# A change to a kernel

A Trainium2 kernel in raw Bass. Each change is traced through the code before it is run; then its result is given, and at the end why.

## The inputs

From the reference program:

~~~python
D_MODEL = 1024
BATCH = 1
SEQ = 1024
DEPTH = 1
DEC_BATCH = 8
DEC_SEQ = 8
PAST_LEN = 2048
PAGE_SIZE = 128
N_HEADS = 8
QK_NOPE = 64
QK_ROPE = 32
V_HEAD = 64
Q_LORA = 384
KV_LORA = 256
D_ATTN = N_HEADS * V_HEAD
D_CONV = D_MODEL // 2
CONV_WIDTH = 31
D_MIX = D_ATTN + D_CONV
D_IN = Q_LORA + KV_LORA + QK_ROPE + 2 * D_CONV
N_MEM = 256
X_HEADS = 4
X_HEAD_DIM = D_MODEL // X_HEADS
D_FF = 2816
FFN_CONV_WIDTH = 3
ROPE_THETA = 10000.0
EPS = 1e-6
Q_BLOCK = 128
NEG_INF = -1e30
ATTN_SCALE = (QK_NOPE + QK_ROPE) ** -0.5
X_SCALE = X_HEAD_DIM ** -0.5
kernel_name = 'hymba_mla_conformer_memxattn_convglu_step'
~~~

The reference program's inputs, by name, type and shape:

~~~text
x_prompt: float32 [1, 1024, 1024]
x_sample: float32 [8, 8, 1024]
cache_kv_latent: float32 [1, 160, 128, 256]
cache_k_rope: float32 [1, 160, 128, 32]
cache_mem_k: float32 [1, 8, 256, 4, 256]
cache_mem_v: float32 [1, 8, 256, 4, 256]
state_conv: float32 [1, 8, 30, 512]
state_ffn_conv: float32 [1, 8, 2, 2816]
page_table: int32 [8, 16]
mem_prompt: float32 [1, 256, 1024]
w_in: float32 [1, 1024, 1696]
g_q_a: float32 [1, 384]
w_q_b: float32 [1, 384, 768]
g_kv_a: float32 [1, 256]
w_uk: float32 [1, 256, 8, 64]
w_uv: float32 [1, 256, 8, 64]
w_dw: float32 [1, 31, 512]
b_dw: float32 [1, 512]
g_cln: float32 [1, 512]
b_cln: float32 [1, 512]
w_out: float32 [1, 1024, 1024]
g_mem: float32 [1, 1024]
w_xq: float32 [1, 1024, 1024]
w_xk: float32 [1, 1024, 1024]
w_xv: float32 [1, 1024, 1024]
w_xo: float32 [1, 1024, 1024]
w_up: float32 [1, 1024, 5632]
w_fdw: float32 [1, 3, 2816]
b_fdw: float32 [1, 2816]
w_down: float32 [1, 2816, 1024]
g_pre_mix: float32 [1, 1024]
g_post_mix: float32 [1, 1024]
g_pre_x: float32 [1, 1024]
g_post_x: float32 [1, 1024]
g_pre_ffn: float32 [1, 1024]
g_post_ffn: float32 [1, 1024]
~~~

## The kernel

This version passes the check below. Parts that the changes do not touch are left out, as marked.

~~~python
from contextlib import ExitStack
import concourse.bass as bass
from concourse import mybir
P = 128
F32 = mybir.dt.float32
F32R = mybir.dt.float32r
I32 = mybir.dt.int32
ALU = mybir.AluOpType
ACT = mybir.ActivationFunctionType
AX_X = mybir.AxisListType.X
D_MODEL, SEQ, DEC_B, DEC_S = 1024, 1024, 8, 8
PAST, PAGE = 2048, 128
HEADS, NOPE, ROPE, VH = 8, 64, 32, 64
Q_LORA, KV_LORA, D_CONV, CONV_W = 384, 256, 512, 31
XH, XD, N_MEM = 4, 256, 256
D_FF, FFN_W = 2816, 3
EPS = 1e-6
SAMPLE = DEC_B * DEC_S
T = SEQ + SAMPLE
KD = D_MODEL // P
KQ, KC, KU, KF = Q_LORA // P, KV_LORA // P, D_CONV // P, D_FF // P
PAGES = PAST // PAGE
PARTS = P // PAGES
PER_ROW = PAGE // PARTS
QT = SEQ // P
SCALE = float(NOPE + ROPE) ** -0.5
X_SCALE = float(XD) ** -0.5
CHUNKS = [(0, 512), (512, 512), (1024, SAMPLE)]
CPAD, FPAD = CONV_W - 1, FFN_W - 1
DOWN_F = 4
# ... lines 31 to 49 left out
    def sem(what):
        made.append(ctx.enter_context(nc.semaphore(f"{stage}_{what}")))
        return made[-1]
# ... lines 53 to 72 left out
def norm_stage(nc, K, name, src, n_k, width, gain, dst, dim, add_to=None, center=False, bias=None, func=None,
               store=None, split=None, prefetch=False):
    chunks = CHUNKS if width == T else [(0, width)]
    with ExitStack() as ctx:
# ... lines 77 to 81 left out
        sem = semaphores(nc, ctx, name)
        summed, mean_ready, centered = sem("summed"), sem("mean_ready"), sem("centered")
# ... lines 84 to 87 left out
        total = region(K.ps, 0)[:, 0:width]
# ... lines 89 to 200 left out
def accumulate(nc, K, out, slot, hi, lo, first=True, last=True, tiles=range(KD), chunks=CHUNKS):
# ... lines 202 to 208 left out
def linear_stage(nc, K, name, dst, n_f, halves, src=None, last=True):
    n = n_f // 2
    hi, lo = halves
    with ExitStack() as ctx:
        sem = semaphores(nc, ctx, name)
        copied = [sem(f"copied{s}") for s in range(2)]
# ... lines 215 to 267 left out
        sem = semaphores(nc, ctx, "glu")
# ... lines 269 to 315 left out
        sem = semaphores(nc, ctx, "rope")
# ... lines 317 to 350 left out
def value_stage(nc, K):
    with ExitStack() as ctx:
        sem = semaphores(nc, ctx, "value")
        wuv_full, summed, copied = (sem(w)
# ... lines 355 to 360 left out
        def _(pe):
            pe.wait_ge(wuv_full, 16)
            for t in range(QT):
                if t >= 4:
                    pe.wait_ge(copied, t - 3)
# ... lines 366 to 368 left out
                mm.then_inc(summed, 1)
        @block.scalar
        def _(act):
            for t in range(QT):
                act.wait_ge(summed, t + 1)
                nc.scalar.activation(K.v[:, t, :], K.ps[:, t % 4, :], ACT.Identity).then_inc(copied, 1)
def prompt_attention_stage(nc, K):
    with ExitStack() as ctx:
        def sb(what, shape):
            return ctx.enter_context(nc.sbuf_tensor(f"mla_{what}", shape, F32))
        sem = semaphores(nc, ctx, "mla")
# ... lines 380 to 386 left out
        prob = sb("prob", [P, 2, SEQ])
        prob_t = sb("prob_t", [P, 2, SEQ])
        top = sb("top", [P, QT])
        neg_top = sb("neg_top", [P, QT])
        den = sb("den", [P, QT])
        inv = sb("inv", [P, QT])
        w_full, proj_done, nope_ready, rope_parts, q_ready, ql_done, ql_copied = (
            sem(x) for x in ("w_full", "proj_done", "nope_ready", "rope_parts", "q_ready", "ql_done", "ql_copied"))
        scored, masked, top_found, top_ready, exped, turned, turned_copied, summed, inv_ready, normed = (
            sem(x) for x in ("scored", "masked", "top_found", "top_ready", "exped", "turned", "turned_copied",
# ... lines 397 to 400 left out
        turn = K.ps[:, 4:6, :].rearrange("p a b -> p (a b)")
        ql_acc = K.ps[:, 6, 0:KC * SAMPLE].rearrange("p (l t) -> p l t", l=KC)
        def score(i):
            return K.ps[:, 2 * (i % 2):2 * (i % 2) + 2, :].rearrange("p a b -> p (a b)")[:, 0:(i + 1) * P]
# ... lines 405 to 411 left out
        def _(pe):
            with pe.Fori(0, HEADS) as h:
                def scores(i):
                    if i >= 2:
                        pe.wait_ge(exped, h * QT + i - 1)
# ... lines 417 to 420 left out
                    mm.then_inc(scored, 1)
                pe.wait_ge(w_full, h * 16 + 16)
                pe.wait_ge(exped, h * QT)
# ... lines 424 to 435 left out
                pe.wait_ge(normed, h * QT)
# ... lines 437 to 443 left out
                for i in range(QT):
                    pe.wait_ge(exped, h * QT + i + 1)
# ... lines 446 to 450 left out
                    mm.then_inc(turned, 1)
# ... lines 452 to 454 left out
                    if i >= 2:
                        pe.wait_ge(normed, h * QT + i - 1)
# ... lines 457 to 459 left out
                    mm.then_inc(summed, 1)
        @block.scalar
        def _(act):
            with act.Fori(0, HEADS) as h:
                def exp(i):
                    act.wait_ge(top_ready, h * QT + i + 1)
                    nc.scalar.activation(prob[:, i % 2, 0:(i + 1) * P], score(i), ACT.Exp, bias=neg_top[:, i:i + 1],
                                         scale=SCALE, accum_out=den[:, i:i + 1]).then_inc(exped, 1)
                act.wait_ge(proj_done, h + 1)
                nc.scalar.activation(qh[0:NOPE, :], q_acc[0:NOPE, :], ACT.Identity).then_inc(nope_ready, 1)
                nc.scalar.activation(K.kh[0:NOPE, 0:SEQ], k_acc, ACT.Identity).then_inc(nope_ready, 1)
                exp(0)
                exp(1)
                for i in range(QT):
                    act.wait_ge(turned, h * QT + i + 1)
                    if i >= 2:
                        act.wait_ge(summed, h * QT + i - 1)
# ... lines 477 to 481 left out
        def _(dve):
            with dve.Fori(0, HEADS) as h:
                def find_top(i):
                    n = h * QT + i + 1
                    diag = score(i)[:, i * P:(i + 1) * P]
                    dve.wait_ge(scored, n)
                    nc.vector.tensor_tensor(diag, diag, K.causal[:, :], ALU.add).then_inc(masked, 1)
                    dve.wait_ge(masked, n)
                    nc.vector.tensor_reduce(top[:, i:i + 1], score(i), AX_X, ALU.max).then_inc(top_found, 1)
                    dve.wait_ge(top_found, n)
                    nc.vector.tensor_scalar(neg_top[:, i:i + 1], top[:, i:i + 1], -SCALE, None, ALU.mult
                                            ).then_inc(top_ready, 1)
                def conv_taps(first, last):
                    base = h * (2 * CONV_W)
                    out_p, out_s = K.cv_prompt[:, bass.ds(h, 1), :], K.cv_sample[:, bass.ds(h * 4, 4), :]
                    for w in range(first, last):
                        in_p = K.u_prompt[:, bass.ds(h, 1), w:w + 512]
                        in_s = K.u_sample[:, bass.ds(h * 4, 4), w:w + DEC_S]
                        scale = K.vecs[:, bass.ds(h * CONV_W + (VEC_AT["w_dw"] + w), 1)]
                        if w == 0:
                            bias = K.vecs[:, bass.ds(h + VEC_AT["b_dw"], 1)]
# ... lines 503 to 526 left out
                for l in range(KC):
                    ins = nc.vector.tensor_copy(
                        K.qlat[:, l, :, bass.ds(h, 1), :].rearrange("p b a s -> p b (a s)"),
                        ql_acc[:, l, :].rearrange("p (b s) -> p b s", b=DEC_B))
                ins.then_inc(ql_copied, 1)
                find_top(0)
                find_top(1)
                for i in range(QT):
                    if i + 2 < QT:
                        find_top(i + 2)
                    conv_taps(7 + 3 * i, 10 + 3 * i)
                    dve.wait_ge(exped, h * QT + i + 1)
                    nc.vector.reciprocal(inv[:, i:i + 1], den[:, i:i + 1]).then_inc(inv_ready, 1)
                    dve.wait_ge(inv_ready, h * QT + i + 1)
                    dve.wait_ge(summed, h * QT + i + 1)
                    nc.vector.tensor_scalar(K.attn[:, i, bass.ds(h * VH, VH)], K.ps[:, 6 + i % 2, 0:VH],
                                            inv[:, i:i + 1], None, ALU.mult).then_inc(normed, 1)
def turn_attention_stage(nc, K):
    with ExitStack() as ctx:
        sem = semaphores(nc, ctx, "turn")
        turned, copied = (sem(w) for w in ("turned", "copied"))
        block = ctx.enter_context(nc.Block())
        @block.tensor
        def _(pe):
            for t in range(QT):
                if t >= 4:
                    pe.wait_ge(copied, t - 3)
                for f in range(4):
                    mm = nc.tensor.transpose(K.ps[:, t % 4, f * P:(f + 1) * P], K.attn[:, t, f * P:(f + 1) * P],
                                             K.ident[:, :])
                mm.then_inc(turned, 1)
        @block.vector
        def _(dve):
            for t in range(QT):
                dve.wait_ge(turned, t + 1)
                nc.vector.tensor_copy(K.mix[:, 0:4, t * P:(t + 1) * P],
                                      K.ps[:, t % 4, :].rearrange("p (f q) -> p f q", f=4)).then_inc(copied, 1)
def paged_attention_stage(nc, K):
    with ExitStack() as ctx:
        def sb(what, shape, dt=F32):
# ... lines 567 to 619 stand in the diff
                if b >= 2:
                    pool.wait_ge(attended, b - 1)
                pool.indirect_dma_start(
                    out=past[b % 2][:, :], out_offset=None, in_=K.A.cache,
                    in_offset=bass.IndirectOffsetOnAxis(ap=K.page_rows[:, b:b + 1], axis=0)
                ).then_inc(gathered[b % 2], 16)
        @block.sync
        def _(sp):
# ... lines 628 to 813 stand in the diff
        summed, copied = (sem(w) for w in ("summed", "copied"))
        block = ctx.enter_context(nc.Block())
        @block.tensor
        def _(pe):
            for j in range(HEADS // 2):
                for par in range(2):
                    for l in range(KC):
                        mm = nc.tensor.matmul(K.ps[:, j, par * SAMPLE:(par + 1) * SAMPLE],
                                              K.wuv[:, l, j * P:(j + 1) * P], K.olat[:, l, 2 * j + par, :],
                                              start=l == 0, stop=l == KC - 1)
                mm.then_inc(summed, 1)
        @block.vector
        def _(dve):
            for j in range(HEADS // 2):
                dve.wait_ge(summed, j + 1)
                for par in range(2):
                    rows = slice(par * VH, (par + 1) * VH)
                    nc.vector.tensor_copy(K.mix[rows, j, SEQ:T], K.ps[rows, j, par * SAMPLE:(par + 1) * SAMPLE])
def memory_stage(nc, K, halves, mem_k, mem_v):
    with ExitStack() as ctx:
        sem = semaphores(nc, ctx, "mem")
        hi, lo = halves
        base, used = K.pair, K.unit_used
        copied = [sem(f"copied{s}") for s in range(2)]
        stored = sem("stored")
        block = ctx.enter_context(nc.Block())
        @block.sync
        def _(sp):
            load_units(sp, K, KD - 1)
            sp.wait_ge(copied[0], KD)
            sp.dma_start(K.A.mem_k_t, mem_k[:, :, :]).then_inc(stored, 16)
            sp.wait_ge(copied[1], KD)
            sp.dma_start(K.A.mem_v_t, mem_v[:, :, :]).then_inc(stored, 16)
# ... lines 847 to 851 left out
        def _(pe):
            with pe.Fori(0, KD) as f:
                pe.wait_ge(K.split_done[0], f + (base + 1))
                pe.wait_ge(copied[0], f)
# ... lines 856 to 858 left out
                pe.wait_ge(copied[1], f)
# ... lines 860 to 868 left out
        def _(act):
            with act.Fori(0, KD) as f:
                act.wait_ge(used[0], f + (base + 1))
                nc.scalar.activation(mem_k[:, bass.ds(f, 1), :], K.ps[:, 0, 0:N_MEM], ACT.Identity
                                     ).then_inc(copied[0], 1)
        @block.vector
        def _(dve):
            with dve.Fori(0, KD) as f:
                dve.wait_ge(used[1], f + (base + 1))
                nc.vector.tensor_copy(mem_v[:, :, bass.ds(f * P, P)], K.ps[:, 1:3, 0:P]).then_inc(copied[1], 1)
    K.pair += KD
    K.fed += KD - 1
def prompt_cross_stage(nc, K, halves, mem_k, mem_v, xo, xq_sample):
    with ExitStack() as ctx:
        def sb(what, shape):
            return ctx.enter_context(nc.sbuf_tensor(f"xp_{what}", shape, F32))
        sem = semaphores(nc, ctx, "xp")
# ... lines 886 to 888 left out
        prob = sb("prob", [P, 2, N_MEM])
        prob_t = sb("prob_t", [P, 2, 2, 512])
        top, neg_top, den, inv = (sb(x, [P, QT]) for x in ("top", "neg_top", "den", "inv"))
        hi, lo = halves
        base, used = K.pair, K.unit_used
        q_copied, kept, scored, top_found, top_ready, exped, inv_ready, normed, turned, turned_copied, summed, out = (
            sem(x) for x in ("q_copied", "kept", "scored", "top_found", "top_ready", "exped", "inv_ready", "normed",
                             "turned", "turned_copied", "summed", "out"))
        block = ctx.enter_context(nc.Block())
        def turn(g):
            return K.ps[:, 2 * g:2 * g + 2, :]
        fed = feed(nc, K, block, XH, True)
        @block.tensor
        def _(pe):
            with pe.Fori(0, XH) as h:
                def scores(i):
                    if i >= 2:
                        pe.wait_ge(exped, h * QT + i - 1)
# ... lines 907 to 910 left out
                    mm.then_inc(scored, 1)
                pe.wait_ge(turned_copied, h * 2)
                pe.wait_ge(out, h * 4)
                for s in range(2):
                    pe.wait_ge(K.split_done[s], h + (base + 1))
                    accumulate(nc, K, region(K.ps, s), s, lambda k, at, n: hi[:, k, at:at + n],
                               lambda k, at, n: lo[:, k, at:at + n]).then_inc(used[s], 1)
# ... lines 918 to 920 left out
                for i in range(QT):
                    g = i // G
                    pe.wait_ge(normed, h * QT + i + 1)
# ... lines 924 to 926 left out
                    mm.then_inc(turned, 1)
                    if i + 2 < QT:
                        scores(i + 2)
                    if i % G == G - 1:
                        pe.wait_ge(turned_copied, h * 2 + g + 1)
                        for f in range(2):
# ... lines 933 to 937 left out
                            mm.then_inc(summed, 1)
        @block.scalar
        def _(act):
            with act.Fori(0, XH) as h:
                def exp(i):
                    act.wait_ge(top_ready, h * QT + i + 1)
                    if i >= 2:
                        act.wait_ge(turned, h * QT + i - 1)
                    nc.scalar.activation(prob[:, i % 2, :], K.ps[:, 6 + i % 2, 0:N_MEM], ACT.Exp,
                                         bias=neg_top[:, i:i + 1], scale=X_SCALE, accum_out=den[:, i:i + 1]
                                         ).then_inc(exped, 1)
                act.wait_ge(used[0], h + (base + 1))
                nc.scalar.activation(q[:, 0, :], region(K.ps, 0), ACT.Identity).then_inc(q_copied, 1)
# ... lines 951 to 954 left out
                for i in range(QT):
                    if i % G == G - 1:
                        act.wait_ge(turned, h * QT + i + 1)
                        g = i // G
                        nc.scalar.activation(prob_t[:, g, :, :], turn(g), ACT.Identity).then_inc(turned_copied, 1)
# ... lines 960 to 962 left out
        def _(dve):
            with dve.Fori(0, XH) as h:
                def find_top(i):
                    n = h * QT + i + 1
                    dve.wait_ge(scored, n)
                    nc.vector.tensor_reduce(top[:, i:i + 1], K.ps[:, 6 + i % 2, 0:N_MEM], AX_X, ALU.max
                                            ).then_inc(top_found, 1)
                    dve.wait_ge(top_found, n)
                    nc.vector.tensor_scalar(neg_top[:, i:i + 1], top[:, i:i + 1], -X_SCALE, None, ALU.mult
                                            ).then_inc(top_ready, 1)
# ... lines 973 to 978 left out
                for i in range(QT):
                    dve.wait_ge(exped, h * QT + i + 1)
                    nc.vector.reciprocal(inv[:, i:i + 1], den[:, i:i + 1]).then_inc(inv_ready, 1)
                    dve.wait_ge(inv_ready, h * QT + i + 1)
                    nc.vector.tensor_scalar(prob[:, i % 2, :], prob[:, i % 2, :], inv[:, i:i + 1], None, ALU.mult
                                            ).then_inc(normed, 1)
                    if i + 2 < QT:
                        find_top(i + 2)
                    if i % G == G - 1:
                        g = i // G
                        for f in range(2):
                            dve.wait_ge(summed, h * 4 + 2 * g + f + 1)
# ... lines 991 to 994 left out
def sample_cross_stage(nc, K, xo, xq_sample):
    with ExitStack() as ctx:
        def sb(what, shape):
            return ctx.enter_context(nc.sbuf_tensor(f"xs_{what}", shape, F32))
        sem = semaphores(nc, ctx, "xs")
        R = XH * DEC_S
# ... lines 1001 to 1004 left out
        prob = sb("prob", [R, 2, N_MEM])
        prob_t = sb("prob_t", [P, 2, 2, R])
        stats = sb("stats", [R, 2, 4])
        loaded = [sem(f"loaded{s}") for s in range(2)]
        cleared, staged, scored, top_found, top_ready, exped, inv_ready, normed, turned, turned_copied, summed, out = (
            sem(x) for x in ("cleared", "staged", "scored", "top_found", "top_ready", "exped", "inv_ready", "normed",
# ... lines 1011 to 1052 left out
        def _(act):
            act.wait_ge(cleared, 1)
            with act.Fori(0, DEC_B // 2) as i:
                for s in range(2):
# ... lines 1057 to 1064 left out
                    nc.scalar.activation(prob[:, s, :], K.ps[0:R, 4 * s, 0:N_MEM], ACT.Exp, bias=stats[:, s, 1:2],
                                         scale=X_SCALE, accum_out=stats[:, s, 2:3]).then_inc(exped, 1)
# ... lines 1067 to 1091 left out
def ffn_stage(nc, K, halves, y):
    hi, lo = halves
    STEPS = KF // 2
    with ExitStack() as ctx:
        def sb(what, shape, dt=F32):
            return ctx.enter_context(nc.sbuf_tensor(f"ffn_{what}", shape, dt))
        sem = semaphores(nc, ctx, "ffn")
# ... lines 1099 to 1101 left out
        last = sb("last", [P, KF, 1 + DEC_B, FPAD])
# ... lines 1103 to 1125 left out
        def _(pe):
# ... lines 1127 to 1133 left out
            def down(f, j, outs):
                pe.wait_ge(hid_made, f)
                for t in range(KD):
# ... lines 1137 to 1142 left out
                    mm = accumulate(nc, K, acc[t % 2], t // DOWN_F, lambda k, at, n: hid_hi[:, k, at:at + n],
                                    lambda k, at, n: hid_lo[:, k, at:at + n],
                                    tiles=[2 * (t % DOWN_F), 2 * (t % DOWN_F) + 1])
# ... lines 1146 to 1155 left out
            for t in range(KD):
# ... lines 1157 to 1162 left out
                accumulate(nc, K, acc[t % 2], t // DOWN_F, lambda k, at, n: hid_hi[:, k, at:at + n],
                           lambda k, at, n: hid_lo[:, k, at:at + n],
                           tiles=[2 * (t % DOWN_F), 2 * (t % DOWN_F) + 1]).then_inc(down_done, 1)
# ... lines 1166 to 1199 left out
        def _(dve):
            def up(f, j):
                dve.wait_ge(g_copied, f * 3 + 3)
                nc.vector.tensor_copy(last[:, bass.ds(f, 1), 0, :].rearrange("p a w -> p (a w)"),
                                      g_prompt[:, SEQ:]).then_inc(kept, 1)
                nc.vector.tensor_copy(last[:, bass.ds(f, 1), 1:, :].rearrange("p a b w -> p (a b) w"),
                                      g_sample[:, :, DEC_S:]).then_inc(kept, 1)
                for w in range(FFN_W):
                    scale = K.vecs[:, bass.ds(f * FFN_W + (VEC_AT["w_fdw"] + w), 1)]
                    in_p, in_s = g_prompt[:, w:w + SEQ], g_sample[:, :, w:w + DEC_S]
                    if w == 0:
                        dve.wait_ge(multiplied, f)
                        bias = K.vecs[:, bass.ds(f + VEC_AT["b_fdw"], 1)]
                        nc.vector.tensor_scalar(conv[:, 0:SEQ], in_p, scale, bias, ALU.mult, ALU.add
                                                ).then_inc(tap_done, 1)
                        nc.vector.tensor_scalar(conv_s, in_s, scale, bias, ALU.mult, ALU.add).then_inc(tap_done, 1)
# ... lines 1216 to 1225 left out
                nc.vector.tensor_tensor(hid[:, :], acc[1], conv[:, :], ALU.mult).then_inc(multiplied, 1)
# ... lines 1227 to 1230 left out
            def add_down(outs):
                for t in range(KD):
                    dve.wait_ge(down_done, outs + t + 1)
                    nc.vector.tensor_tensor(y[:, t, :], acc[t % 2], y[:, t, :], ALU.add).then_inc(added, 1)
# ... lines 1235 to 1252 left out
def build(nc, A):
    K = Names()
    K.A = A
    with ExitStack() as top:
        def sb(stack, name, shape, dt=F32, side="left"):
            return stack.enter_context(nc.sbuf_tensor(name, shape, dt, side=side))
        K.ps = top.enter_context(nc.psum_tensor("ps", [P, 8, 512], F32))
        K.s_load = top.enter_context(nc.semaphore("s_load"))
        K.unit_in, K.hi_done, K.split_done, K.unit_used = (
            [top.enter_context(nc.semaphore(f"{x}{s}")) for s in range(2)]
            for x in ("unit_in", "hi_done", "split_done", "unit_used"))
        K.may_split, K.may_fetch = (top.enter_context(nc.semaphore(x)) for x in ("may_split", "may_fetch"))
        K.pair = K.fed = 0
        K.x = sb(top, "x", [P, KD, T])
        K.raw = sb(top, "raw", [P, 2, KD * P])
        K.w_hi, K.w_lo = (sb(top, n, [P, 2, KD * P], F32R) for n in ("w_hi", "w_lo"))
        K.vecs = sb(top, "vecs", [P, N_VEC])
        K.ident, K.ones, K.causal = (sb(top, n, [P, P]) for n in ("ident", "ones", "causal"))
        K.pages, K.part, K.page_rows = (sb(top, n, [P, DEC_B], I32) for n in ("pages", "part", "page_rows"))
        K.eps = sb(top, "eps", [P, 1])
# ... lines 1273 to 1276 left out
                K.qlat = sb(mixer, "qlat", [P, KC * DEC_B, HEADS * DEC_S], F32, "right")[:, :, :].rearrange(
                    "p (l b) (h s) -> p l b h s", l=KC, h=HEADS)
                K.qpe = sb(mixer, "qpe", [P, DEC_B, HEADS * DEC_S], F32, "right")[:, :, :].rearrange(
                    "p b (h s) -> p b h s", h=HEADS)
# ... lines 1281 to 1316 left out
                K.olat = sb(mixer, "olat", [P, KC, HEADS, SAMPLE], F32, "right")
# ... lines 1318 to 1356 left out
                return 1
            norm_stage(nc, K, "post_ffn", y, KD, T, "g_post_ffn", K.x, D_MODEL, add_to=K.x, store=store_y)
OUTS = {
    "y_t": [P, KD, T], "kv_latent_t": [P, KC, T], "k_rope_t": [ROPE, T],
    "conv_prompt_t": [KU, P, CPAD], "conv_sample_t": [KU, P, DEC_B, CPAD],
    "ffn_state_t": [P, KF, 1 + DEC_B, FPAD], "mem_k_t": [P, KD, N_MEM], "mem_v_t": [P, 2, D_MODEL],
}
def kernel(**inputs):
    import numpy as np
    import concourse.bacc as bacc
    from concourse.bass_utils import run_bass_kernel_spmd
    a = {k: np.asarray(v) for k, v in inputs.items()}
    w = {k: v[0] for k, v in a.items() if k[0:2] in ("w_", "g_", "b_")}
    def by_feature(rows):
        return rows.reshape(rows.shape[0], -1, P).transpose(2, 1, 0)
    def tiles(m):
        k, f = m.shape
        return m.reshape(k // P, P, f // P, P).transpose(2, 1, 0, 3).reshape(f // P, P, k)
    def columns(v):
        return v.reshape(-1, P, int(v.size // v.shape[0])).transpose(1, 0, 2).reshape(P, -1)
    d = {}
    d["x_t"] = by_feature(np.concatenate([a["x_prompt"][0], a["x_sample"].reshape(SAMPLE, D_MODEL)]))
    d["mem_t"] = by_feature(a["mem_prompt"][0])
    twice = np.repeat(np.arange(KU), 2)
    per_feature = dict(w, w_fdw=w["w_fdw"].T,
                       w_dw=w["w_dw"].T.reshape(KU, P, CONV_W)[twice].reshape(-1, CONV_W),
                       b_dw=w["b_dw"].reshape(KU, P)[twice].reshape(-1))
    d["vecs"] = np.concatenate([columns(per_feature[n]) for n, _ in VEC_SIZES], axis=1)
    pos = np.concatenate([np.arange(SEQ), PAST + np.tile(np.arange(DEC_S), DEC_B)]).astype(np.float32)
    half = ROPE // 2
    inv = (np.float32(10000.0) ** (-np.arange(half, dtype=np.float32) / np.float32(half))).astype(np.float32)
    ang = (pos[None, :] * inv[:, None]).astype(np.float32)
    cos, sin = np.cos(ang), np.sin(ang)
# ... lines 1390 to 1398 stand in the diff
    cuts = np.cumsum([Q_LORA, KV_LORA, ROPE, D_CONV])
    wq, wc, wpe, wa, wb = np.split(w["w_in"], cuts, axis=1)
    glu = np.concatenate([x for k in range(KU) for x in (wb[:, k * P:(k + 1) * P], wa[:, k * P:(k + 1) * P])], axis=1)
    units = [tiles(np.concatenate([wq, wc, wpe, wpe, wpe, swapped(wpe), glu], axis=1)), tiles(w["w_out"]),
             np.stack([tiles(w["w_xk"]), tiles(w["w_xv"])], axis=1).reshape(2 * KD, P, D_MODEL),
             tiles(w["w_xq"]), tiles(w["w_xo"])]
    heads = w["w_q_b"].reshape(KQ, P, HEADS, NOPE + ROPE)
    heads = np.concatenate([heads, swapped(heads[..., NOPE:])], axis=-1).transpose(2, 1, 0, 3).reshape(HEADS, P, -1)
    uk = w["w_uk"].reshape(KC, P, HEADS, NOPE).transpose(2, 1, 0, 3).reshape(HEADS, P, -1)
    uk_t = w["w_uk"].transpose(1, 2, 0)
    d["w_head_t"] = np.concatenate([heads, uk, np.concatenate([uk_t, uk_t], axis=1)], axis=2)
    d["w_uv_t"] = w["w_uv"].reshape(KC, P, HEADS * VH).transpose(1, 0, 2)
    value, gate = np.split(w["w_up"], 2, axis=1)
    up = np.stack([tiles(gate), tiles(value)], axis=1)
    down = w["w_down"].reshape(KF // 2, 2, P, KD // DOWN_F, DOWN_F, P).transpose(0, 3, 2, 4, 1, 5)
    down = down.reshape(KF // 2, KD // DOWN_F, P, D_MODEL)
    units += [up[0], up[1]]
    for i in range(1, KF // 2):
        units += [up[2 * i], down[i - 1], up[2 * i + 1]]
    d["units"] = np.concatenate(units + [down[-1]])
    d["cache"] = np.concatenate([a["cache_kv_latent"][0].reshape(-1, PER_ROW * KV_LORA),
                                 a["cache_k_rope"][0].reshape(-1, PER_ROW * ROPE)], axis=1)
    d["pages"] = np.repeat(a["page_table"].T, PARTS, axis=0)
    d["cache_k_t"] = a["cache_mem_k"][0].reshape(DEC_B, N_MEM, KD, P).transpose(0, 3, 2, 1)
    d["cache_v_t"] = a["cache_mem_v"][0].reshape(DEC_B, 2, P, D_MODEL).transpose(0, 2, 1, 3)
    d["state_conv_t"] = a["state_conv"][0].reshape(DEC_B, CPAD, KU, P).transpose(2, 3, 0, 1)
    d["state_ffn_t"] = a["state_ffn_conv"][0].reshape(DEC_B, FPAD, KF, P).transpose(3, 2, 0, 1)
    nc = bacc.Bacc("TRN2", target_bir_lowering=False, num_devices=1)
    A, arrays = Names(), {}
    for name, arr in d.items():
        arr = np.ascontiguousarray(arr)
        arrays[f"in_{name}"] = arr
        A.__dict__[name] = nc.dram_tensor(f"in_{name}", arr.shape, mybir.dt.from_np(arr.dtype),
# ... lines 1432 to 1450 left out
~~~

## The check

Each version is built for the chip and then run in the instruction-level simulator with its race detector on. The run must end, and the outputs must be finite and agree with the reference within bounds. A version can fail by a data race, a semaphore race, a deadlock, NaN or inf, wrong values, a read of memory that it has not written, or a refusal by the build. The simulator fills memory that was never written with NaN and refuses most reads of bytes that still belong to an earlier tile. The race detector takes semaphore waits and drains, with what follows from them, as order. Queue order serves between TensorE's matmuls and transposes, except in the row-tile case below; on another engine it does not order a compute instruction's write after an earlier compute instruction's read, whatever the distance. It also counts as data races, when nothing orders them, two engines on one PSUM bank and 32-partition quadrant, reads included; two matmuls from different row tiles of one tiling mode into one bank and quadrant; and two Pool instructions in which different Q7 cores both read or both write the same 16 partitions, the cores being counted from each operand's start partition. A wait on an engine's compute instruction covers its earlier compute instructions. Most reads of SBUF or PSUM bytes last written under another tensor's name are refused, padding included.

## Change 1, to the kernel above

~~~diff
--- before.py
+++ after.py
@@ -567,53 +567,54 @@
             return ctx.enter_context(nc.sbuf_tensor(f"paged_{what}", shape, dt))
         sem = semaphores(nc, ctx, "paged")
         R = HEADS * DEC_S
-        TILES = PER_ROW
-        PER_BANK = 512 // P
-        GROUPS = TILES * KC // PER_BANK
+        BANK = 512 // P
+        GROUPS = PER_ROW * KC // BANK
         ROPE_AT = PER_ROW * KV_LORA
+        ACT_GROUPS, DVE_GROUPS = [0, 1, 2, GROUPS - 1, GROUPS], list(range(3, GROUPS - 1))
         past = [sb(f"past{s}", [P, PER_ROW * (KV_LORA + ROPE)]) for s in range(2)]
-        q_rope = sb("q_rope", [P, DEC_B, PER_BANK * R])
-        rope_t = sb("rope_t", [P, PER_BANK * P])
-        lat_t = sb("lat_t", [P, 2, PER_BANK * P])
+        all_q_rope = sb("all_q_rope", [P, DEC_B, BANK * R])
+        q_rope = sb("q_rope", [P, BANK * R])
+        q_lat = sb("q_lat", [P, KC, R])
+        rope_t = sb("rope_t", [P, BANK * P])
+        lat_t = sb("lat_t", [P, KC, PAST])
         new_rope_t = sb("new_rope_t", [P, SAMPLE])
         new_rows = sb("new_rows", [SAMPLE, KV_LORA])
-        shifted = sb("shifted", [P, TILES + 1, R])
-        prob = sb("prob", [P, TILES + 1, R])
-        top = sb("top", [P, R])
-        mask = sb("mask", [SAMPLE, DEC_B * R])
-        tops = sb("tops", [P, R])
-        row_top = sb("row_top", [R, 1])
-        diag = sb("diag", [R, R])
-        part_sum = sb("part_sum", [P, R])
-        inv = sb("inv", [P, R])
+        mask = sb("mask", [R, DEC_B * SAMPLE])
+        prob = sb("prob", [R, PAST + SAMPLE])
+        prob_t = sb("prob_t", [P, PER_ROW * R])
+        prob_new = sb("prob_new", [SAMPLE, R])
+        o = sb("o", [R, KV_LORA])
+        tops, sums = sb("tops", [R, 3]), sb("sums", [R, 4])
         gathered = [sem(f"gathered{s}") for s in range(2)]
-        prepared, rows_turned, rows_copied = sem("prepared"), sem("rows_turned"), sem("rows_copied")
-        turned, act_copied, dve_copied = sem("turned"), sem("act_copied"), sem("dve_copied")
-        scored, new_scored = sem("scored"), sem("new_scored")
-        tile_top, new_masked, top_ready, top_turned = (
-            sem("tile_top"), sem("new_masked"), sem("top_ready"), sem("top_turned"))
-        top_found, diag_ready, top_spread, shift_done = (
-            sem("top_found"), sem("diag_ready"), sem("top_spread"), sem("shift_done"))
-        exped, part_summed, attended, summed, inv_ready, normed, may_go = (
-            sem("exped"), sem("part_summed"), sem("attended"), sem("summed"), sem("inv_ready"), sem("normed"),
-            sem("may_go"))
-        mask_in, tops_ready = sem("mask_in"), sem("tops_ready")
+        prepared, rows_turned, rows_copied, mask_in = (
+            sem(x) for x in ("prepared", "rows_turned", "rows_copied", "mask_in"))
+        turned, act_copied, dve_copied, staged, scored = (
+            sem(x) for x in ("turned", "act_copied", "dve_copied", "staged", "scored"))
+        new_masked, tops_found, top_ready, exped, summed, inv_ready = (
+            sem(x) for x in ("new_masked", "tops_found", "top_ready", "exped", "summed", "inv_ready"))
+        probs_turned, act_probs, dve_probs, attended, normed, o_turned, o_copied, may_go = (
+            sem(x) for x in ("probs_turned", "act_probs", "dve_probs", "attended", "normed", "o_turned", "o_copied",
+                             "may_go"))
         block = ctx.enter_context(nc.Block())
-        scores = [K.ps[:, 2 * s:2 * s + 2, :].rearrange("p a (t r) -> p (a t) r", r=R) for s in range(2)]
-        o = K.ps[:, 6, 0:KC * R].rearrange("p (l r) -> p l r", l=KC)
-        total = K.ps[:, 6, KC * R:(KC + 1) * R]
-        s_new = K.ps[0:SAMPLE, 7, 0:R]
-        spread = K.ps[:, 7, R:2 * R]
-        top_turn = K.ps[0:R, 7, 2 * R:2 * R + P]
-        def bank(s, q):
-            return K.ps[:, 4 + ((GROUPS + 1) * s + q) % 2, :]
-        ACT_GROUPS, DVE_GROUPS = GROUPS // 2 + 1, GROUPS // 2
-        def sequences(engine, step):
-            with engine.Fori(0, DEC_B // 2 - 1) as i:
+        scores = K.ps[0:R, 0:BANK, :].rearrange("p a b -> p (a b)")
+        prob_banks = [K.ps[:, 6, :], K.ps[:, 5, :]]
+        last = K.ps[:, 7, :]
+        o_acc, s_new = last[0:R, 0:KV_LORA], last[0:R, 256:256 + SAMPLE]
+        new_turn, o_turn = last[0:SAMPLE, 320:320 + R], last[:, 384:384 + KC * R]
+        half = PER_ROW // 2 * R
+        def bank(q):
+            return K.ps[:, 4 + q % 2, :]
+        def token(position):
+            own, j = divmod(position, BANK)
+            return j * BANK + own
+        def sequences(step):
+            def loop(engine):
+                with engine.Fori(0, DEC_B // 2 - 1) as i:
+                    for s in range(2):
+                        step(2 * i + s, s, True)
                 for s in range(2):
-                    step(2 * i + s, s, True)
-            for s in range(2):
-                step(DEC_B - 2 + s, s, s == 0)
+                    step(DEC_B - 2 + s, s, s == 0)
+            return loop
         @block.gpsimd
         def _(pool):
             for b in range(DEC_B):
@@ -628,186 +629,170 @@
             sp.dma_start(mask[:, :], K.A.new_mask).then_inc(mask_in, 16)
         @block.tensor
         def _(pe):
-            def turn(b, s, q, tiles):
-                if q == 0:
-                    pe.wait_ge(dve_copied, b * DVE_GROUPS)
-                elif q == 1:
-                    pe.wait_ge(act_copied, b * ACT_GROUPS)
-                elif q % 2 == 0:
-                    pe.wait_ge(act_copied, b * ACT_GROUPS + q // 2)
+            def copied(b, q):
+                if q in ACT_GROUPS:
+                    pe.wait_ge(act_copied, b * len(ACT_GROUPS) + (ACT_GROUPS.index(q) + 1))
                 else:
-                    pe.wait_ge(dve_copied, b * DVE_GROUPS + q // 2)
-                for j, at in enumerate(tiles):
-                    mm = nc.tensor.transpose(bank(s, q)[:, j * P:(j + 1) * P], past[s][:, at:at + P], K.ident[:, :])
-                mm.then_inc(turned, 1)
-            def turn_rope(b, s):
-                turn(b, s, 0, [ROPE_AT + j * P for j in range(PER_BANK)])
-            def turn_latents(b, s, g):
-                turn(b, s, g + 1, [(g * PER_BANK + j) * P for j in range(PER_BANK)])
-            def score_latents(b, s, g):
-                if g % 2 == 0:
-                    pe.wait_ge(dve_copied, b * DVE_GROUPS + g // 2 + 1)
-                else:
-                    pe.wait_ge(act_copied, b * ACT_GROUPS + g // 2 + 2)
-                for t in range(g * PER_BANK // KC, (g + 1) * PER_BANK // KC):
-                    j, own = divmod(t, PER_BANK)
-                    nc.tensor.matmul(scores[s][:, t, :], rope_t[:, j * P:(j + 1) * P],
-                                     q_rope[:, bass.ds(b, 1), own * R:(own + 1) * R].rearrange("p a r -> p (a r)"),
-                                     start=True, stop=False)
+                    pe.wait_ge(dve_copied, b * len(DVE_GROUPS) + (DVE_GROUPS.index(q) + 1))
+            def turn(b, s):
+                for q in range(GROUPS + 1):
+                    if q == 0:
+                        pe.wait_ge(act_copied, b * len(ACT_GROUPS))
+                        tiles = [ROPE_AT + j * P for j in range(BANK)]
+                    else:
+                        if q >= 2:
+                            copied(b, q - 2)
+                        tiles = [(token(t) * KC + l) * P for l in range(KC) for t in (2 * q - 2, 2 * q - 1)]
+                    for j, at in enumerate(tiles):
+                        mm = nc.tensor.transpose(bank(q)[:, j * P:(j + 1) * P], past[s][:, at:at + P], K.ident[:, :])
+                    mm.then_inc(turned, 1)
+            def score(b, between=None):
+                copied(b, GROUPS)
+                copied(b, GROUPS - 2)
+                pe.wait_ge(staged, 2 * b + 2)
+                for c in range(BANK):
+                    at = slice(c * 512, (c + 1) * 512)
+                    nc.tensor.matmul(scores[:, at], q_rope[:, c * R:(c + 1) * R], rope_t[:, :], start=True, stop=False)
                     for l in range(KC):
-                        at = (t * KC + l) % PER_BANK * P
-                        mm = nc.tensor.matmul(scores[s][:, t, :], lat_t[:, g % 2, at:at + P],
-                                              K.qlat[:, l, bass.ds(b, 1), :, :].rearrange("p a h s -> p (a h s)"),
-                                              start=False, stop=l == KC - 1)
+                        nc.tensor.matmul(scores[:, at], q_lat[:, l, :], lat_t[:, l, at], start=False, stop=l == KC - 1)
+                    if c == 1 and between is not None:
+                        between()
+                nc.tensor.matmul(s_new, q_rope[:, 2 * R:3 * R], new_rope_t[:, :], start=True, stop=False)
+                for l in range(KC):
+                    mm = nc.tensor.matmul(s_new, q_lat[:, l, :], K.c[:, l, SEQ:T], start=False, stop=l == KC - 1)
                 mm.then_inc(scored, 1)
-            def turn_top(b):
-                pe.wait_ge(top_ready, b + 1)
+            def attend(b, s, more):
+                pe.wait_ge(exped, 2 * b + 2)
+                if more:
+                    copied(b + 1, GROUPS - 1)
                 pe.sem_inc(may_go, 1)
-                nc.tensor.transpose(top_turn, top[:, :], K.ident[:, :]).then_inc(top_turned, 1)
-            def spread_top(b):
-                pe.wait_ge(diag_ready, b + 1)
-                nc.tensor.matmul(spread, K.ones[0:R, :], diag[:, :], start=True, stop=True).then_inc(top_spread, 1)
-            def score_new(b):
-                pe.wait_ge(shift_done, b)
+                for h in range(2):
+                    for j in range(PER_ROW // 2):
+                        t = h * (PER_ROW // 2) + j
+                        mm = nc.tensor.transpose(prob_banks[h][:, j * R:(j + 1) * R], prob[:, t * P:(t + 1) * P],
+                                                 K.ident[0:R, 0:R])
+                    if h == 0:
+                        mm.then_inc(probs_turned, 1)
+                nc.tensor.transpose(new_turn, prob[:, PAST:], K.ident[0:R, 0:R]).then_inc(probs_turned, 1)
+                pe.wait_ge(act_probs, b + 1)
+                for t in range(PER_ROW):
+                    if t == PER_ROW // 2:
+                        pe.wait_ge(dve_probs, b + 1)
+                    at = token(t) * KV_LORA
+                    nc.tensor.matmul(o_acc, prob_t[:, t * R:(t + 1) * R], past[s][:, at:at + KV_LORA], start=t == 0,
+                                     stop=False)
+                nc.tensor.matmul(o_acc, prob_new[:, :], new_rows[:, :], start=False, stop=True).then_inc(attended, 1)
+            def turn_out(b):
+                pe.wait_ge(normed, b + 1)
                 pe.sem_inc(may_go, 1)
                 for l in range(KC):
-                    nc.tensor.matmul(s_new, K.c[:, l, SEQ:T],
-                                     K.qlat[:, l, bass.ds(b, 1), :, :].rearrange("p a h s -> p (a h s)"),
-                                     start=l == 0, stop=False)
-                nc.tensor.matmul(s_new, new_rope_t[:, :], q_rope[:, bass.ds(b, 1), 2 * R:3 * R].rearrange(
-                    "p a r -> p (a r)"), start=False, stop=True).then_inc(new_scored, 1)
-            def attend(b, s):
-                pe.wait_ge(exped, b + 1)
-                pe.wait_ge(normed, b * KC)
-                for l in range(KC):
-                    for t in range(TILES):
-                        at = t * KV_LORA + l * P
-                        nc.tensor.matmul(o[:, l, :], past[s][:, at:at + P], prob[:, t, :], start=t == 0, stop=False)
-                    mm = nc.tensor.matmul(o[:, l, :], new_rows[:, l * P:(l + 1) * P], prob[0:SAMPLE, TILES, :],
-                                          start=False, stop=True)
-                mm.then_inc(attended, 1)
-                pe.wait_ge(part_summed, b + 1)
-                nc.tensor.matmul(total, K.ones[:, :], part_sum[:, :], start=True, stop=True).then_inc(summed, 1)
-            def prepare(b, s, before=None):
-                turn_rope(b, s)
-                turn_latents(b, s, 0)
-                if before is not None:
-                    turn_top(before)
-                turn_latents(b, s, 1)
-                if before is not None:
-                    pe.wait_ge(shift_done, before)
-                score_latents(b, s, 0)
-                turn_latents(b, s, 2)
-                if before is not None:
-                    spread_top(before)
-                score_latents(b, s, 1)
-                for g in range(3, GROUPS):
-                    turn_latents(b, s, g)
-                    score_latents(b, s, g - 1)
-                score_latents(b, s, GROUPS - 1)
-                score_new(b)
+                    mm = nc.tensor.transpose(o_turn[:, l * R:(l + 1) * R], o[:, l * P:(l + 1) * P],
+                                             K.ident[0:R, 0:R])
+                mm.then_inc(o_turned, 1)
             pe.wait_ge(prepared, 5)
             for l in range(KC):
-                mm = nc.tensor.transpose(K.ps[0:SAMPLE, 7, l * P:(l + 1) * P], K.c[:, l, SEQ:T], K.ident[:, :])
+                mm = nc.tensor.transpose(last[0:SAMPLE, l * P:(l + 1) * P], K.c[:, l, SEQ:T], K.ident[:, :])
             mm.then_inc(rows_turned, 1)
             pe.wait_ge(gathered[0], 16)
+            turn(0, 0)
             pe.wait_ge(rows_copied, 1)
-            prepare(0, 0)
+            score(0)
             def step(b, s, more):
                 if more:
                     pe.wait_ge(gathered[1 - s], 8 * (b + s) + 16)
-                    prepare(b + 1, 1 - s, b)
+                    pe.wait_ge(dve_probs, b)
+                    turn(b + 1, 1 - s)
+                attend(b, s, more)
+                if more:
+                    score(b + 1, lambda: turn_out(b))
                 else:
-                    turn_top(b)
-                    spread_top(b)
-                attend(b, s)
-            sequences(pe, step)
+                    turn_out(b)
+            sequences(step)(pe)
         @block.scalar
         def _(act):
-            def copies(b, s, groups):
+            def copies(b, groups):
                 for q in groups:
-                    act.wait_ge(turned, b * (GROUPS + 1) + q + 1)
+                    act.wait_ge(turned, b * (GROUPS + 1) + (q + 1))
                     if q == 0:
-                        act.wait_ge(scored, b * GROUPS)
-                        nc.scalar.activation(rope_t[:, :], bank(s, q), ACT.Identity).then_inc(act_copied, 1)
-                        continue
-                    act.wait_ge(scored, b * GROUPS + max(q - 2, 0))
-                    nc.scalar.activation(lat_t[:, (q - 1) % 2, :], bank(s, q), ACT.Identity).then_inc(act_copied, 1)
-            copies(0, 0, range(0, GROUPS + 1, 2))
+                        nc.scalar.activation(rope_t[:, :], bank(q), ACT.Identity).then_inc(act_copied, 1)
+                    else:
+                        nc.scalar.activation(lat_t[:, :, (2 * q - 2) * P:2 * q * P],
+                                             bank(q).rearrange("p (l c) -> p l c", l=KC), ACT.Identity
+                                             ).then_inc(act_copied, 1)
+            def stage(b):
+                act.wait_ge(scored, b)
+                nc.scalar.activation(q_lat[:, :, :], K.qlat[:, :, bass.ds(b, 1), :, :].rearrange(
+                    "p l a h s -> p l (a h s)"), ACT.Identity).then_inc(staged, 1)
+                nc.scalar.activation(q_rope[:, :], all_q_rope[:, bass.ds(b, 1), :].rearrange("p a r -> p (a r)"),
+                                     ACT.Identity).then_inc(staged, 1)
+            act.wait_ge(prepared, 5)
+            stage(0)
+            copies(0, ACT_GROUPS)
             def step(b, s, more):
                 if more:
-                    copies(b + 1, 1 - s, range(0, GROUPS - 2, 2))
-                act.wait_ge(shift_done, b + 1)
+                    stage(b + 1)
+                    copies(b + 1, ACT_GROUPS[0:3])
+                act.wait_ge(top_ready, b + 1)
+                act.wait_ge(probs_turned, 2 * b)
+                nc.scalar.activation(prob[:, 0:PAST], scores, ACT.Exp, bias=tops[:, 2:3], scale=SCALE,
+                                     accum_out=sums[:, 0:1]).then_inc(exped, 1)
+                nc.scalar.activation(prob[:, PAST:], s_new, ACT.Exp, bias=tops[:, 2:3], scale=SCALE,
+                                     accum_out=sums[:, 1:2]).then_inc(exped, 1)
+                if more:
+                    copies(b + 1, ACT_GROUPS[3:])
+                act.wait_ge(probs_turned, 2 * b + 1)
                 act.wait_ge(attended, b)
-                act.wait_ge(part_summed, b)
-                nc.scalar.activation(prob[:, :, :], shifted[:, :, :], ACT.Exp, scale=SCALE).then_inc(exped, 1)
-                if more:
-                    copies(b + 1, 1 - s, range(GROUPS - 2, GROUPS + 1, 2))
-            sequences(act, step)
+                nc.scalar.activation(prob_t[:, 0:half], prob_banks[0], ACT.Identity).then_inc(act_probs, 1)
+            sequences(step)(act)
         @block.vector
         def _(dve):
-            def copies(b, s, groups):
-                for q in groups:
-                    dve.wait_ge(turned, b * (GROUPS + 1) + q + 1)
-                    dve.wait_ge(scored, b * GROUPS + max(q - 2, 0))
-                    nc.vector.tensor_copy(lat_t[:, (q - 1) % 2, :], bank(s, q)).then_inc(dve_copied, 1)
-            nc.vector.memset(q_rope[:, :, :], 0.0).then_inc(prepared, 1)
-            nc.vector.memset(shifted[64:128, TILES, :], -1e30).then_inc(prepared, 1)
+            def copies(b):
+                dve.wait_ge(scored, b)
+                for q in DVE_GROUPS:
+                    dve.wait_ge(turned, b * (GROUPS + 1) + (q + 1))
+                    nc.vector.tensor_copy(lat_t[:, :, (2 * q - 2) * P:2 * q * P],
+                                          bank(q).rearrange("p (l c) -> p l c", l=KC)).then_inc(dve_copied, 1)
+            nc.vector.memset(all_q_rope[:, :, :], 0.0).then_inc(prepared, 1)
             nc.vector.memset(new_rope_t[:, :], 0.0).then_inc(prepared, 1)
-            dve.wait_ge(prepared, 3)
+            dve.wait_ge(prepared, 2)
+            for own in range(BANK):
+                ins = nc.vector.tensor_copy(all_q_rope[own * ROPE:(own + 1) * ROPE, :, own * R:(own + 1) * R],
+                                            K.qpe[64:96, :, :, :].rearrange("p b h s -> p b (h s)"))
+            ins.then_inc(prepared, 2)
             nc.vector.tensor_copy(new_rope_t[64:96, :], K.kh[64:96, SEQ:T]).then_inc(prepared, 1)
-            for j in range(PER_BANK):
-                ins = nc.vector.tensor_copy(q_rope[j * ROPE:(j + 1) * ROPE, :, j * R:(j + 1) * R],
-                                            K.qpe[64:96, :, :, :].rearrange("p b h s -> p b (h s)"))
-            ins.then_inc(prepared, 1)
             dve.wait_ge(rows_turned, 1)
-            nc.vector.tensor_copy(new_rows[:, :], K.ps[0:SAMPLE, 7, 0:KV_LORA]).then_inc(rows_copied, 1)
-            copies(0, 0, range(1, GROUPS + 1, 2))
+            nc.vector.tensor_copy(new_rows[:, :], last[0:SAMPLE, 0:KV_LORA]).then_inc(rows_copied, 1)
+            copies(0)
             dve.wait_ge(mask_in, 16)
-            def norm(b):
-                dve.wait_ge(summed, b + 1)
-                nc.vector.reciprocal(inv[:, :], total).then_inc(inv_ready, 1)
-                dve.wait_ge(inv_ready, b + 1)
-                for l in range(KC):
-                    nc.vector.tensor_tensor(
-                        K.olat[:, l, :, bass.ds(b * DEC_S, DEC_S)], o[:, l, :].rearrange("p (h s) -> p h s", h=HEADS),
-                        inv[:, :].rearrange("p (h s) -> p h s", h=HEADS), ALU.mult).then_inc(normed, 1)
-            def step(b, s, more, first=False):
-                dve.wait_ge(scored, b * GROUPS + GROUPS)
-                nc.vector.tensor_reduce(top[:, :], scores[s].rearrange("p t r -> p r t"), AX_X, ALU.max
-                                        ).then_inc(tile_top, 1)
-                dve.wait_ge(new_scored, b + 1)
-                dve.wait_ge(exped, b)
-                nc.vector.tensor_tensor(shifted[0:SAMPLE, TILES, :], s_new, mask[:, bass.ds(b * R, R)], ALU.add
+            def step(b, s, more):
+                dve.wait_ge(scored, b + 1)
+                nc.vector.tensor_tensor(s_new, s_new, mask[:, bass.ds(b * SAMPLE, SAMPLE)], ALU.add
                                         ).then_inc(new_masked, 1)
-                dve.wait_ge(tile_top, b + 1)
+                nc.vector.tensor_reduce(tops[:, 0:1], scores, AX_X, ALU.max).then_inc(tops_found, 1)
                 dve.wait_ge(new_masked, b + 1)
-                nc.vector.tensor_tensor(top[0:SAMPLE, :], top[0:SAMPLE, :], shifted[0:SAMPLE, TILES, :], ALU.max
+                nc.vector.tensor_reduce(tops[:, 1:2], s_new, AX_X, ALU.max).then_inc(tops_found, 1)
+                dve.wait_ge(tops_found, 2 * b + 2)
+                nc.vector.tensor_scalar(tops[:, 2:3], tops[:, 0:1], tops[:, 1:2], -SCALE, ALU.max, ALU.mult
                                         ).then_inc(top_ready, 1)
                 if more:
-                    copies(b + 1, 1 - s, [1])
-                dve.wait_ge(top_turned, b + 1)
-                nc.vector.tensor_reduce(row_top[:, :], top_turn, AX_X, ALU.max).then_inc(top_found, 1)
-                dve.wait_ge(top_found, b + 1)
-                nc.vector.tensor_scalar(diag[:, :], K.ident[0:R, 0:R], row_top[:, 0:1], None, ALU.mult
-                                        ).then_inc(diag_ready, 1)
-                if more:
-                    copies(b + 1, 1 - s, [3])
-                dve.wait_ge(top_spread, b + 1)
-                nc.vector.tensor_copy(tops[:, :], spread).then_inc(tops_ready, 1)
-                dve.wait_ge(tops_ready, b + 1)
-                nc.vector.tensor_tensor(shifted[:, 0:TILES, :], scores[s], tops[:, :].unsqueeze(1).broadcast_to(
-                    [P, TILES, R]), ALU.subtract)
-                nc.vector.tensor_tensor(shifted[0:SAMPLE, TILES, :], shifted[0:SAMPLE, TILES, :], tops[0:SAMPLE, :],
-                                        ALU.subtract).then_inc(shift_done, 1)
-                if more:
-                    copies(b + 1, 1 - s, range(5, GROUPS + 1, 2))
-                dve.wait_ge(exped, b + 1)
-                dve.wait_ge(summed, b)
-                nc.vector.tensor_reduce(part_sum[:, :], prob[:, :, :].rearrange("p t r -> p r t"), AX_X, ALU.add
-                                        ).then_inc(part_summed, 1)
-                norm(b)
-            sequences(dve, step)
+                    copies(b + 1)
+                dve.wait_ge(exped, 2 * b + 2)
+                nc.vector.tensor_tensor(sums[:, 2:3], sums[:, 0:1], sums[:, 1:2], ALU.add).then_inc(summed, 1)
+                dve.wait_ge(summed, b + 1)
+                nc.vector.reciprocal(sums[:, 3:4], sums[:, 2:3]).then_inc(inv_ready, 1)
+                dve.wait_ge(probs_turned, 2 * b + 2)
+                dve.wait_ge(attended, b)
+                nc.vector.tensor_copy(prob_new[:, :], new_turn)
+                nc.vector.tensor_copy(prob_t[:, half:], prob_banks[1]).then_inc(dve_probs, 1)
+                dve.wait_ge(inv_ready, b + 1)
+                dve.wait_ge(attended, b + 1)
+                nc.vector.tensor_scalar(o[:, :], o_acc, sums[:, 3:4], None, ALU.mult).then_inc(normed, 1)
+                dve.wait_ge(o_turned, b + 1)
+                for l in range(KC):
+                    nc.vector.tensor_copy(K.olat[:, l, :, bass.ds(b * DEC_S, DEC_S)],
+                                          o_turn[:, l * R:(l + 1) * R].rearrange("p (h s) -> p h s", h=HEADS)
+                                          ).then_inc(o_copied, 1)
+            sequences(step)(dve)
 def sample_value_stage(nc, K):
     with ExitStack() as ctx:
         sem = semaphores(nc, ctx, "sv")
@@ -1390,9 +1375,9 @@
     d["rope"] = np.concatenate([cos, cos, -sin, sin]).astype(np.float32)
     d["ident"] = np.eye(P, dtype=np.float32)
     d["causal"] = np.triu(np.full((P, P), -1e30, np.float32), 1)
-    same = np.eye(DEC_B, dtype=bool)[:, None, :, None] & np.triu(np.ones((DEC_S, DEC_S), bool))[None, :, None, :]
+    same = np.eye(DEC_B, dtype=bool)[None, :, :, None] & np.tril(np.ones((DEC_S, DEC_S), bool))[:, None, None, :]
     mask = np.where(same, 0.0, -1e30).astype(np.float32)
-    d["new_mask"] = np.repeat(mask[:, :, :, None, :], HEADS, axis=3).reshape(SAMPLE, -1)
+    d["new_mask"] = np.tile(mask.reshape(DEC_S, -1), (HEADS, 1))
     d["part"] = np.tile((np.arange(P, dtype=np.int32) % PARTS)[:, None], (1, DEC_B))
     def swapped(cols):
         return np.concatenate([cols[..., half:], cols[..., :half]], axis=-1)
~~~

### Trace

1. Hunks in order.
- Hunk 1: new SBUF tiles (`all_q_rope`, `q_lat`, `lat_t` [P,2,2048], `prob` [64,2112], `prob_t`, `prob_new`, `o`, `tops`, `sums`), new semaphores. PSUM map: `scores` banks 0-3; `bank(q)` 4/5; `prob_banks` 6 and 5; bank 7 holds `o_acc` (columns 0:256), `s_new` (256:320), `new_turn` (320:384), `o_turn` (384:512).
- Hunk 2: PE, ACT and DVE programs rewritten, with queries on partitions.
- Hunk 3: host mask becomes [64, 512].

2. Constants. PAGES=16, PARTS=8, PER_ROW=16, BANK=4, GROUPS=8, R=64, half=512. ACT_GROUPS=[0,1,2,7,8] (5 per sequence), DVE_GROUPS=[3,4,5,6] (4), `turned` 9 per sequence. PE order: turn(0), score(0), then turn(b+1), attend(b), score(b+1) with turn_out(b) after c=1. `gathered[1-s] >= 8*(b+s)+16` gives 16 for b=0, 32 for b=1 (sequence 2, second gather into past0), 64 for b=6 (sequence 7); these match. `prepared` totals 1+1+2+1=5.

3. Values. Position c*4+j has token j*4+c. Rope tile j holds tokens 4j..4j+3 on row blocks `own`, so `q_rope[:, c*R:]` picks token 4j+c at column j*128, which is position 4c+j of `lat_t`. `attend` uses `token(t)` likewise. The mask reshapes to [s, (b, b', s')], true for b=b' and s'<=s, tiled over heads; `ds(b*SAMPLE, SAMPLE)` selects sequence b. The indexing agrees.

4. Banks 4/5 in `turn`. q>=2 waits `copied(b, q-2)`, the last reader of the same bank. q=0 waits `act_copied >= 5b`, which covers q=7 and q=8 of the earlier sequence. Bank 5 as `prob_banks[1]`: `attend` waits `copied(b+1, 7)` before writing, which follows DVE's q=5 copy through PE's wait at q=7. The next `turn` waits `dve_probs >= b`. Bank 6 is rewritten only after `act_probs >= b+1` in the previous `attend`. These close.

5. Deadlock? In step b ACT copies q=0,1,2 of b+1, waits `top_ready >= b+1`, runs both exps, then copies 7 and 8. PE's turns q=7 and q=8 need copies 5 and 6, which DVE issues after `top_ready`. `attend` needs `exped >= 2b+2` and ACT's q=7, both reachable. DVE's `o_turned >= b+1` comes from turn_out(b) inside score(b+1), which needs copies 8 and 6, `staged >= 2b+4` and `normed >= b+1`, all issued earlier. For b=7 `turn_out` follows `attend` directly. No cycle appears.

6. SBUF write-after-read.
- `stage(b+1)` waits `scored >= b+1`; the later ACT copies into `rope_t`/`lat_t` follow that wait, and DVE's `copies` has the same one.
- `tops` written in step b+1: ACT's reads are covered by DVE's `exped >= 2b+2`. DVE's own read of columns 0:2 is covered through `top_ready`, ACT, `exped`.
- `sums[:,0:2]` rewritten by exp(b+1): the DVE add precedes `top_ready` b+2 on DVE, which ACT waits on.
- `sums[:,2:3]` read by the reciprocal: `inv_ready` is waited. `sums[:,3:4]` read by the `normed` op: covered through PE's `normed` wait and `o_turned`.
- `prob`: ACT waits `probs_turned >= 2b`. `prob_t`/`prob_new`: `attended >= b`. `o`: DVE waits `o_turned >= b+1` in step b.

7. Banks 0-3. score(b+1) writes after `attend` waited `exped >= 2b+2`, and ACT's exps followed `top_ready`, hence DVE's reduce. ACT reads only after `top_ready`. Closed.

8. Bank 7, early accesses. `last[0:SAMPLE]` transposes, DVE copy, `rows_copied`, then score(0) writes `s_new`. DVE mask and max precede `top_ready`; ACT's exp on `s_new` follows; PE writes `new_turn` after `exped`. DVE reads `new_turn` after `probs_turned >= 2b+2`.

9. Does PE write `o_acc` while DVE reads `new_turn`? `nc.vector.tensor_copy(prob_new[:, :], new_turn)` reads bank 7, partitions 0:64. PE waits `act_probs >= b+1` and begins the matmuls into `o_acc` at t=0, bank 7, partitions 0:64. `pe.wait_ge(dve_probs, b + 1)` comes only at `t == PER_ROW // 2`, t=8. For b=0: ACT's `act_probs` increment depends on `probs_turned >= 1` and `attended >= 0`, not on DVE's copy. DVE's copy depends on `probs_turned >= 2` and nothing from the matmuls t=0..7. Neither side is ordered against the other: PE matmuls t=0..7 and the DVE read share bank 7, quadrants 0 and 1, at columns 0:256 against 320:384. The Trainium skill, page "PSUM — Partial Sum Buffer", states that a TensorE write and a VectorE read in one bank and quadrant collide even at disjoint columns, and the check counts this pair as a data race. It is present in step 0. The timing favours overlap too: DVE starts right after the `new_turn` transpose, PE after a 512-column ACT copy.

10. Second bank-7 place. After turn_out(b) increments `o_turned`, DVE copies `o_turn` (bank 7, all quadrants). PE goes on with c=2,3, then `nc.tensor.matmul(s_new, ...)` into bank 7, partitions 0:64. `o_copied` is incremented but no printed line waits on it. The s_new matmuls of score(b+1) are thus unordered against DVE's `o_turn` reads: a second bank conflict, first at b=0, later than step 9.

11. Accumulation bits in bank 7. `o_acc` opens with `start=t == 0` after the `new_turn` transpose and closes before turn_out; `s_new` opens after the `o_turn` transposes. No group is interleaved with another start in its bank, since turn_out touches bank 7 only while scores use banks 0-3.

12. Legality and space. Matmul outputs are at most 512 columns; `K.ident[0:R, 0:R]` matches the 64-partition inputs. The two pointer scalars rule holds (one pointer, one immediate). DVE ops take one PSUM tensor. ACT reads 2048 PSUM columns, under the 4K limit. Space: `lat_t` grows 12 KiB, `prob` plus `prob_t` about 12.4 KiB against 8.5 KiB of removed `shifted`/`prob`, about 17 KiB more in all; the total cannot be formed from the printed lines. The 64-row transposes all use row tile 0.

13. Semaphores. `staged`, `exped` and `tops_found` each come from one engine, waited at full pair counts. `prepared >= 2` is met only by the two memsets. `may_go` is never waited on in the printed lines.

14. Weighing. Values, counts and SBUF ordering close. Two unordered PE-write/DVE-read pairs on bank 7 remain, both structural on every schedule: step 9 (`o_acc` t=0..7 against the `new_turn` copy) is met first, step 10 second. A space refusal is possible but not shown. The forecast is a data race by PSUM bank conflict in the first sequence.

Verdict before the run: it fails with a data race (chance of passing: 4 in 100).

### Result

The version failed with a data race.

~~~text
PsumBankConflict: PSUM bank conflict (core 0): PE WRITE(ps) and the earlier DVE READ(ps) both use PSUM bank 7, partitions 0-31, and nothing orders them: the earlier instruction is DVE instruction #979 and engine PE is only synchronized with DVE instructions through #976.
Prior Instruction I-3405 : DVE TensorCopy wait:S[paged_attended]>=R[DVE_tmp_3359] out=[dt.float32@paged_prob_new_set:[[64, 64], [1, 64]]] in=[dt.float32@ps_set+3904:[[4096, 64], [1, 64]]] 
Current Instruction I-2844 :  PE Matmult wait:S[paged_act_probs]>=R[PE_tmp_2753] out=[dt.float32@ps_set+3584:[[4096, 64], [1, 256]]] in=[dt.float32@paged_past0_set:[[4608, 128], [1, 256]], dt.float32@paged_prob_t_set:[[1024, 128], [1, 64]]] start_tensor_calc=True stop_tensor_calc=False tile_size=(128, 64) tile_position=(0, 0) 
~~~

## Trying a fix

Step 9 found it: #979 reads `new_turn` (3904 = 7*512+320); I-2844 writes `o_acc` (3584 = 7*512), bank 7, partitions 0-31 named, PE synchronized only through #976. `dve_probs` must be waited before t=0. Step 10's `o_turn` reads need an `o_copied` wait before `s_new`.

~~~diff
--- before.py
+++ after.py
@@ -658,4 +658,5 @@
                     if c == 1 and between is not None:
                         between()
+                pe.wait_ge(o_copied, b * KC)
                 nc.tensor.matmul(s_new, q_rope[:, 2 * R:3 * R], new_rope_t[:, :], start=True, stop=False)
                 for l in range(KC):
@@ -676,7 +677,6 @@
                 nc.tensor.transpose(new_turn, prob[:, PAST:], K.ident[0:R, 0:R]).then_inc(probs_turned, 1)
                 pe.wait_ge(act_probs, b + 1)
+                pe.wait_ge(dve_probs, b + 1)
                 for t in range(PER_ROW):
-                    if t == PER_ROW // 2:
-                        pe.wait_ge(dve_probs, b + 1)
                     at = token(t) * KV_LORA
                     nc.tensor.matmul(o_acc, prob_t[:, t * R:(t + 1) * R], past[s][:, at:at + KV_LORA], start=t == 0,
~~~

`dve_probs` follows both DVE copies, which need nothing from the matmuls behind the moved wait. `o_copied` rises by KC per sequence, so `score(b)` waits for exactly the b earlier ones; those copies need only `o_turned`, issued inside the same `score` before the wait. No cycle appears, and the last sequence adds no wait. The other banks close in the trace. The remaining risk is a value error or a hidden race behind the first message. Chance of passing: 88 in 100.

The patched version passed the check.

The run confirms that moving the `dve_probs` wait before t = 0 removes the reported conflict; the `o_copied` hunk was not tested alone, and the patched version was not run on a chip. The patch cures the fault. It gives up the overlap of the first eight `o_acc` matmuls with DVE's two copies, and that of the `s_new` matmuls with DVE's `o_turn` copies. "the last sequence adds no wait" is false: its `score` carries `o_copied >= 14`, seven earlier sequences times KC = 2.

## Why change 1 failed

The Trainium skill, "PSUM — Partial Sum Buffer", gives the rule: two engines in one bank and quadrant collide even at disjoint columns, with status 1004 and wrong reads. A chip is harmed when the two overlap (not run).

Before the change, `o` lay in bank 6 behind `normed >= b * KC`. In bank 7, after the row transposes, waits on `rows_copied`, `shift_done`, `top_ready` and `diag_ready` held each PE write behind DVE's earlier accesses.

The trace in hindsight. Step 9 decided it and named the pair in the message. One figure in step 12 is off: "about 12.4 KiB" is (2112 + 1024)·4 = 12,544 bytes, 12.25 KiB; the total growth near 17 KiB stands. The space doubt of steps 12 and 14, which rested on left-out allocations, is settled: the build accepted the kernel. Step 9's timing remark was a guess, and the message does not name the sequence. Step 10's `o_turn` against `s_new` conflict follows from the code but was not run on its own; the patched version orders that pair through `o_copied`.

To carry over. When a change packs several regions into one PSUM bank, list each engine's access to that bank and find the semaphore wait, or chain of waits, that orders every two accesses by different engines in the same quadrant, reads and writes alike, VectorE against ScalarE included. Disjoint columns give no protection, and a wait placed halfway through a matmul loop does not cover the trips before it.
